# A change to a kernel

A Trainium2 kernel in Tile for eight cores. Each change is traced through the code before it is run; then its result is given, and at the end why.

## The inputs

From the reference program:

~~~python
D_MODEL = 1024
BATCH = 1
SEQ = 512
DEPTH = 1
CTX_LEN = 256
GRID_W = 64
EPS = 1e-6
CHUNK = 128
A_GROUPS = 8
A_WIDTH = 1024
A_GROUP_DIM = A_WIDTH // A_GROUPS
N_HEADS = 16
N_KV_HEADS = 4
HEAD_DIM = 64
B_WIDTH = N_HEADS * HEAD_DIM
KV_WIDTH = N_KV_HEADS * HEAD_DIM
WINDOW = 128
BLOCK = 128
ROPE_BASE = 10000.0
N_EXPERTS = 16
CAPACITY_FACTOR = 2
D_EXPERT = 2048
OFF_U = 0
OFF_VA = OFF_U + A_WIDTH
OFF_Q = OFF_VA + A_WIDTH
OFF_K = OFF_Q + B_WIDTH
OFF_VB = OFF_K + KV_WIDTH
OFF_GATE = OFF_VB + KV_WIDTH
IN_COLS = OFF_GATE + 2 * D_MODEL
kernel_name = "hybrid_gmlp_window_gqa_ec_moe_dit"
_drawn_inputs = setup_float32
def setup_float32(seed: int = 0) -> dict:
    key = jax.random.key(0)
    ks = jax.random.split(key, 24)
    f32 = jnp.float32
    D = D_MODEL
    def nrm(k, shape, s):
        return jax.random.normal(k, shape, f32) * s
    return {
        "x": nrm(ks[0], (BATCH, SEQ, D), 1.0),
        "c": nrm(ks[1], (BATCH, D), 1.0),
        "ctx": nrm(ks[2], (BATCH, CTX_LEN, D), 1.0),
        "c_ctx": nrm(ks[3], (D,), 1.0),
        "w_ada": nrm(ks[4], (DEPTH, D, 6 * D), 0.3 * D ** -0.5),
        "b_ada": nrm(ks[5], (DEPTH, 6 * D), 0.02),
        "norm1_g": 1.0 + nrm(ks[6], (DEPTH, D), 0.05),
        "w_in": nrm(ks[7], (DEPTH, D, IN_COLS), D ** -0.5),
        "b_merge_gate": nrm(ks[8], (DEPTH, 2 * D), 0.02),
        "gmlp_ln_g": 1.0 + nrm(ks[9], (DEPTH, A_WIDTH), 0.05),
        "gmlp_ln_b": nrm(ks[10], (DEPTH, A_WIDTH), 0.02),
        "w_spatial": nrm(ks[11], (DEPTH, A_GROUPS, CHUNK, CHUNK), CHUNK ** -0.5),
        "b_spatial": nrm(ks[12], (DEPTH, A_GROUPS, CHUNK), 0.02),
        "attn_sink": nrm(ks[13], (DEPTH, N_HEADS), 0.5),
        "w_proj_a": nrm(ks[14], (DEPTH, A_WIDTH, D), A_WIDTH ** -0.5),
        "w_proj_b": nrm(ks[15], (DEPTH, B_WIDTH, D), B_WIDTH ** -0.5),
        "w_out": nrm(ks[16], (DEPTH, D, D), D ** -0.5),
        "norm2_g": 1.0 + nrm(ks[17], (DEPTH, D), 0.05),
        "w_router": nrm(ks[18], (DEPTH, D, N_EXPERTS), D ** -0.5),
        "w_exp_gate": nrm(ks[19], (DEPTH, N_EXPERTS, D, D_EXPERT), D ** -0.5),
        "w_exp_up": nrm(ks[20], (DEPTH, N_EXPERTS, D, D_EXPERT), D ** -0.5),
        "w_exp_down": nrm(ks[21], (DEPTH, N_EXPERTS, D_EXPERT, D), D_EXPERT ** -0.5),
        "final_g": 1.0 + nrm(ks[22], (D,), 0.05),
    }
def setup_float32(seed=0):
    import zlib
    import numpy as np
    out = dict(_drawn_inputs(seed))
    spreads = {}
    factors = {'ctx': 8.0,
     'c_ctx': 6.148,
     'b_ada': 5.619,
     'norm1_g': 8.0,
     'b_merge_gate': 8.0,
     'gmlp_ln_g': 8.0,
     'gmlp_ln_b': 8.0,
     'b_spatial': 8.0,
     'attn_sink': 8.0,
     'w_proj_b': 3.535,
     'norm2_g': 8.0}
    for name, (base, spread) in spreads.items():
        noise = np.random.default_rng([zlib.crc32(name.encode()), seed]).standard_normal(out[name].shape)
        drawn = base * np.exp(spread * noise) if base else spread * noise
        out[name] = __import__('jax').numpy.asarray(drawn.astype(out[name].dtype))
    for name, factor in factors.items():
        out[name] = (out[name] * factor).astype(out[name].dtype)
    return out
def setup_inputs():
    return {k: jnp.asarray(v).astype(jnp.bfloat16) for k, v in setup_float32(0).items()}
~~~

## The kernel

This version passes the check below.

~~~python
import numpy as np
import ml_dtypes
import concourse.bass as bass
from concourse import mybir
BF = mybir.dt.bfloat16
F32 = mybir.dt.float32
F16 = mybir.dt.float16
ACT = mybir.ActivationFunctionType
ALU = mybir.AluOpType
AX = mybir.AxisListType
GROUPS = [list(range(8))]
EPS = 1e-6
def input_shard_spec():
    a = ("core_a", "core_b", "hbm")
    return {
        "w_ada": (None, None, a),
        "b_ada": (None, a),
        "w_spatial": (None, a, None, None),
        "b_spatial": (None, a, None),
        "gmlp_ln_g": (None, a),
        "gmlp_ln_b": (None, a),
        "attn_sink": (None, a),
        "w_exp_gate": (None, a, None, None),
        "w_exp_up": (None, a, None, None),
        "w_exp_down": (None, a, None, None),
    }
def _consts():
    p = np.arange(128)
    q = np.arange(128)
    ident = (p[:, None] == q[None, :]).astype(np.float32)
    maskp = np.where(q[None, :] >= p[:, None], 0.0, -1e30).astype(np.float32)
    maskn = np.where(q[None, :] <= p[:, None], 0.0, -1e30).astype(np.float32)
    tri = (q[None, :] > p[:, None]).astype(np.float32)
    iota = np.broadcast_to(np.arange(64, dtype=np.float32)[None], (128, 64))
    fold = (p[:, None] % 64 == q[None, :] % 64).astype(np.float32)
    cb = np.concatenate([ident, maskp, maskn, tri, iota, fold], axis=1)
    dim = 32
    fr = 10000.0 ** (-np.arange(0, dim, 2, dtype=np.float32) / dim)
    j = p % 64
    is_row = j < 32
    f = fr[j % 16][:, None]
    sg = np.where(j % 32 < 16, -1.0, 1.0)[:, None]
    rows = np.arange(8)[None, :]
    cols = np.arange(64)[None, :]
    ca = np.where(is_row[:, None], np.cos(rows * f), 1.0)
    cbm = np.where(is_row[:, None], 1.0, np.cos(cols * f))
    sa = np.where(is_row[:, None], sg * np.sin(rows * f), 1.0)
    sb = np.where(is_row[:, None], 1.0, sg * np.sin(cols * f))
    jc = (p % 64)[:, None]
    cf = np.concatenate([ca, cbm, sa, sb, jc], axis=1).astype(np.float32)
    sel = np.zeros((8, 128, 4, 64), np.float32)
    for r in range(8):
        for m in range(64):
            t = 64 * r + m
            sel[r, t % 128, t // 128, m] = 1.0
    return (cb.astype(ml_dtypes.bfloat16), cf,
            sel.reshape(8, 128, 256).astype(ml_dtypes.bfloat16))
def kernel(tc, ins, outs):
    nc = tc.nc
    cb_np, cf_np, sel_np = _consts()
    cb_d = nc.inline_tensor(cb_np, name="const_b")
    cf_d = nc.inline_tensor(cf_np, name="const_f")
    sel_d = nc.inline_tensor(sel_np, name="const_sel")
    pid_sp = nc.sync.partition_id()
    pid_v = nc.vector.partition_id()
    def ag(out_t, in_t, rearrange=False):
        with tc.collective(replica_groups=GROUPS, shared_outs=[out_t], sems=1) as cc:
            (r,) = cc.sems
            if rearrange:
                inc = cc.remote_dma_broadcast_einops(out_t, in_t, remote_sem=r, rearrange="R p S f -> S p R f")
            else:
                inc = cc.remote_dma_broadcast_einops(out_t, in_t, remote_sem=r, repeat="R p f -> S p R f")
            cc.wait_inc(r, inc, acquire=[out_t])
    mm = nc.tensor.matmul
    dma = nc.sync.dma_start
    def gated(d, g):
        if g is not None:
            tc.add_manual_dep(d.ins, g.ins.name, mybir.DependencyInfo(mybir.DependencyClass.Sync, mybir.DependencyReason.DATA))
    from contextlib import ExitStack
    with ExitStack() as es:
        pool = es.enter_context(tc.sbuf_pool(name="main", bufs=1))
        wpool = es.enter_context(tc.sbuf_pool(name="wts", bufs=13))
        ps = es.enter_context(tc.psum_pool(name="ps", bufs=4))
        ps2 = es.enter_context(tc.psum_pool(name="ps2", bufs=2))
        rows_t = pool.tile([32, 128], BF, name="rows_t")
        cb = pool.tile([128, cb_np.shape[1]], BF, name="cb")
        bada = pool.tile([1, 768], BF, name="bada", tag="dg")
        x_t = pool.tile([128, 6, 1024], BF, name="x_t", tag="s2")
        xin = ins["x"][0].rearrange("(i p) d -> p i d", p=128)
        wada = pool.tile([128, 8, 768], BF, name="wada", tag="s1")
        wain = ins["w_ada"][0].rearrange("(k p) f -> p k f", p=128)
        adma = nc.scalar.dma_start
        dma(out=wada[:, 0:4], in_=wain[:, 0:4])
        adma(out=rows_t[0:8, :], in_=ins["c"][0].rearrange("(k p) -> k p", p=128))
        adma(out=rows_t[8:16, :], in_=ins["c_ctx"].rearrange("(k p) -> k p", p=128))
        adma(out=rows_t[16:24, :], in_=ins["norm1_g"][0].rearrange("(k p) -> k p", p=128))
        adma(out=rows_t[24:32, :], in_=ins["norm2_g"][0].rearrange("(k p) -> k p", p=128))
        adma(out=cb[:], in_=cb_d[:, :])
        adma(out=bada[:], in_=ins["b_ada"][:, :])
        dma(out=wada[:, 4:8], in_=wain[:, 4:8])
        dma(out=x_t[:, 0:2, :], in_=xin[:, 0:2, :])
        dma(out=x_t[:, 2:4, :], in_=xin[:, 2:4, :])
        cf = pool.tile([128, 145], F32, name="cf")
        dma(out=cf[:], in_=cf_d[:, :])
        snk = pool.tile([1, 2], BF, name="snk")
        dma(out=snk[:], in_=ins["attn_sink"][:, :])
        wsp = pool.tile([128, 128], BF, name="wsp")
        dma(out=wsp[:], in_=ins["w_spatial"][0, 0])
        bsp = pool.tile([1, 128], BF, name="bsp")
        dma(out=bsp[:], in_=ins["b_spatial"][0])
        lng = pool.tile([128, 2, 128], BF, name="lng")
        dma(out=lng[:, 0, :], in_=ins["gmlp_ln_g"][0].partition_broadcast(128))
        dma(out=lng[:, 1, :], in_=ins["gmlp_ln_b"][0].partition_broadcast(128))
        gr = []
        for g in range(2):
            t = pool.tile([1, 128], BF, name=f"gr{g}")
            dma(out=t[:], in_=ins["b_merge_gate"][:, bass.ds(pid_sp * 128 + 1024 * g, 128)])
            gr.append(t)
        wg, wu, wd = {}, {}, {}
        order = []
        for c in range(4):
            for n, st in (("w_exp_gate", wg), ("w_exp_up", wu)):
                for e in range(2):
                    order.append((n, st, e, c))
        for dc in (0, 2, 1, 3):
            for e in range(2):
                order.append(("w_exp_down", wd, e, dc))
        spare = {11: "s1", 12: "s3"}
        halves = []
        def mk(idx, n, st, e, c, kh):
            def go(gate):
                if kh == 0:
                    wp_, kw = (pool, {"tag": spare[idx]}) if idx in spare else (wpool, {})
                    st[e, c] = wp_.tile([128, 16, 256] if n == "w_exp_down" else [128, 8, 512], BF, name="wchunk", **kw)
                t = st[e, c]
                cw = t.shape[2]
                kn = t.shape[1] // 2
                src = ins[n][0, e].rearrange("(k p) f -> p k f", p=128)[:, kn * kh:kn * kh + kn, cw * c:cw * c + cw]
                gated(dma(out=t[:, kn * kh:kn * kh + kn], in_=src), gate)
            return go
        for idx, (n, st, e, c) in enumerate(order):
            halves += [mk(idx, n, st, e, c, 0), mk(idx, n, st, e, c, 1)]
        halves[-2], halves[-3] = halves[-3], halves[-2]
        halves = iter(halves)
        def wload(cnt, gate):
            for _ in range(cnt):
                next(halves)(gate)
        ident = cb[:, 0:128]
        maskp = cb[:, 128:256]
        maskn = cb[:, 256:384]
        tri = cb[:, 384:512]
        iota = cb[:, 512:576]
        foldb = cb[:, 576:704]
        ident16 = pool.tile([128, 128], F16, name="ident16")
        nc.vector.tensor_copy(ident16[:], ident)
        ident16 = ident16[:]
        identf = pool.tile([128, 128], F32, name="identf")
        nc.gpsimd.tensor_copy(identf[:], ident)
        foldf = pool.tile([128, 128], F32, name="foldf")
        nc.gpsimd.tensor_copy(foldf[:], foldb)
        ones = pool.tile([128, 128], BF, name="ones")
        nc.vector.memset(ones[:], 1.0)
        onesf = pool.tile([128, 128], F32, name="onesf")
        nc.vector.memset(onesf[:], 1.0)
        mh = pool.tile([128, 1], F32, name="mh")
        nc.vector.memset(mh[:], -0.5)
        NOSYNC = mybir.DependencyInfo(mybir.DependencyClass.NoSync, mybir.DependencyReason.DATA)
        def warm(n, lhs, src, after=None):
            pd = ps2.tile([128, 512], F32, name="b")
            for j in range(n):
                d = mm(pd[:], lhs, src, start=True, stop=True)
                if j == 0 and after is not None:
                    tc.add_manual_dep(d.ins, after.ins.name, NOSYNC)
        pr = ps.tile([128, 32], BF, name="a")
        nc.tensor.transpose(pr[:], rows_t[:], ident[0:32, 0:32])
        colsT = pool.tile([128, 32], F32, name="colsT")
        nc.vector.tensor_copy(colsT[:], pr[:])
        th = pool.tile([128, 16], F32, name="th")
        nc.scalar.activation(th[:], colsT[:, 0:16], ACT.Tanh, scale=0.5)
        nc.vector.tensor_scalar(th[:], th[:], 0.5, 0.5, ALU.mult, ALU.add)
        sc = pool.tile([128, 8, 2], F16, name="sc")
        nc.vector.tensor_tensor(sc[:], th[:].rearrange("p (a k) -> p k a", a=2), colsT[:, 0:16].rearrange("p (a k) -> p k a", a=2), ALU.mult)
        ssx = pool.tile([128, 6], F32, name="ssx")
        junk = pool.tile([128, 1024], BF, name="junk")
        junk2 = pool.tile([128, 1024], BF, name="junk2", tag="t3")
        rsx = pool.tile([128, 6], F32, name="rsx")
        xs = pool.tile([128, 4, 128], BF, name="xs")
        Dg = pool.tile([128, 6, 128], F16, name="Dg", tag="dg")
        def stats(lo, hi):
            for i in range(lo, hi):
                if i % 2 == 0:
                    nc.scalar.activation(junk[:], x_t[:, i, :], ACT.Square, accum_out=ssx[:, i:i + 1])
                else:
                    nc.vector.scalar_tensor_tensor(junk2[:], x_t[:, i, :], 1.0, x_t[:, i, :], ALU.mult, ALU.mult, accum_out=ssx[:, i:i + 1])
            nc.vector.tensor_scalar(rsx[:, lo:hi], ssx[:, lo:hi], 1.0 / 1024, EPS, ALU.mult, ALU.add)
            nc.gpsimd.tensor_tensor(rsx[:, lo:hi], rsx[:, lo:hi], mh[:, 0:1].to_broadcast([128, hi - lo]), ALU.pow)
            for i in range(lo, hi):
                nc.vector.tensor_scalar(Dg[:, i, :], ident16, rsx[:, i:i + 1], None, ALU.mult)
        pm = ps2.tile([128, 2, 512], F32, name="b")
        for kh in range(2):
            for j in range(6):
                o = pm[:, kh, 2 * j:2 * j + 2]
                for k in range(4 * kh, 4 * kh + 4):
                    mm(o, wada[:, k, 128 * j:128 * j + 128], sc[:, k, :], start=k == 4 * kh, stop=kh == 0 and k == 3)
                if kh == 1:
                    mm(o, bada[0:1, 128 * j:128 * j + 128], ones[0:1, 0:2], start=False, stop=True)
        warm(18, ident, wada[:, 7, 0:512])
        modl = pool.tile([128, 12], F32, name="modl")
        nc.vector.tensor_copy(modl[:], pm[:, 0, 0:12])
        g_mod = nc.vector.tensor_tensor(modl[:], modl[:], pm[:, 1, 0:12], ALU.add)
        modg = pool.tile([128, 8, 12], F32, name="modg")
        ag(modg[:], modl[:])
        stats(0, 4)
        pxk = {}
        def xT(k):
            pxk[k] = ps.tile([128, 512], F32, name="a")
            for i in range(4):
                mm(pxk[k][:, 128 * i:128 * i + 128], x_t[:, i, 128 * k:128 * k + 128], Dg[:, i, :], start=True, stop=True)
        win = pool.tile([128, 8, 832], BF, name="win", tag="s3")
        wi = ins["w_in"][0].rearrange("(k p) f -> p k f", p=128)
        kvh = pid_sp // 2
        gated(dma(out=x_t[:, 4:6, :], in_=ins["ctx"][0].rearrange("(i p) d -> p i d", p=128)), g_mod)
        gated(dma(out=win[:, :, 128:256], in_=wi[:, :, bass.ds(pid_sp * 128 + 1024, 128)]), g_mod)
        dma(out=win[:, :, 256:320], in_=wi[:, :, bass.ds(kvh * 64 + 3328, 64)])
        dma(out=win[:, :, 320:448], in_=wi[:, :, bass.ds(pid_sp * 128 + 2048, 128)])
        dma(out=win[:, :, 448:512], in_=wi[:, :, bass.ds(kvh * 64 + 3072, 64)])
        dma(out=win[:, :, 0:128], in_=wi[:, :, bass.ds(pid_sp * 128, 128)])
        dma(out=win[:, :, 576:704], in_=wi[:, :, bass.ds(pid_sp * 128 + 3584, 128)])
        dma(out=win[:, :, 704:832], in_=wi[:, :, bass.ds(pid_sp * 128 + 4608, 128)])
        nc.vector.tensor_copy(xs[:], x_t[:, 0:4, bass.ds(pid_v * 128, 128)])
        mod = modg[:].rearrange("p r (j a) -> p (r j) a", a=2)
        gs1 = pool.tile([128, 8, 2], F32, name="gs1")
        for a in range(2):
            nc.vector.scalar_tensor_tensor(gs1[:, :, a], mod[:, 8:16, a], 1.0, colsT[:, 16:24], ALU.add, ALU.mult)
        sh1 = pool.tile([128, 8, 2], F32, name="sh1")
        nc.vector.tensor_copy(sh1[:], mod[:, 0:8, :])
        hT = pool.tile([128, 8, 768], F16, name="hT", tag="s4")
        for k in range(8):
            xT(k)
            if k % 2:
                g_h = nc.vector.tensor_scalar(hT[:, k, 0:512], pxk[k][:], gs1[:, k, 0:1], sh1[:, k, 0:1], ALU.mult, ALU.add)
            else:
                nc.scalar.activation(hT[:, k, 0:512], pxk[k][:], ACT.Identity, scale=gs1[:, k, 0:1], bias=sh1[:, k, 0:1])
        def ctx_T():
            stats(4, 6)
            for k in range(8):
                if k % 4 == 0:
                    pcc = ps2.tile([128, 4, 256], F32, name="b")
                for i in range(2):
                    mm(pcc[:, k % 4, 128 * i:128 * i + 128], x_t[:, 4 + i, 128 * k:128 * k + 128], Dg[:, 4 + i, :], start=True, stop=True)
                if k % 2:
                    nc.scalar.activation(hT[:, k, 512:768], pcc[:, k % 4, :], ACT.Identity, scale=gs1[:, k, 1:2], bias=sh1[:, k, 1:2])
                else:
                    nc.vector.tensor_scalar(hT[:, k, 512:768], pcc[:, k % 4, :], gs1[:, k, 1:2], sh1[:, k, 1:2], ALU.mult, ALU.add)
        ctab = pool.tile([128, 512], F32, name="ctab", tag="ctab")
        stab = pool.tile([128, 512], F32, name="stab", tag="t3")
        for t, o in ((ctab, 0), (stab, 72)):
            nc.gpsimd.tensor_tensor(t[:].rearrange("p (a b) -> p a b", a=8),
                                    cf[:, o:o + 8].unsqueeze(2).to_broadcast([128, 8, 64]),
                                    cf[:, o + 8:o + 72].unsqueeze(1).to_broadcast([128, 8, 64]), ALU.mult)
        vga = pool.tile([128, 4, 128], F32, name="vga", tag="t5")
        vat = pool.tile([128, 6, 64], F16, name="vat")
        st2 = pool.tile([128, 8], F32, name="st2")
        for i in range(4):
            pv = ps.tile([128, 192], F32, name="a")
            for k in range(8):
                mm(pv[:], hT[:, k, 128 * i:128 * i + 128], win[:, k, 128:320], start=k == 0, stop=k == 7)
            nc.scalar.activation(vga[:, i, :], pv[:, 0:128], ACT.Gelu_apprx_tanh, accum_out=st2[:, i:i + 1])
            nc.vector.tensor_copy(vat[:, i, :], pv[:, 128:192])
            g_st = nc.vector.scalar_tensor_tensor(junk[:, 0:128], vga[:, i, :], 1.0, vga[:, i, :], ALU.mult, ALU.mult, accum_out=st2[:, 4 + i:5 + i])
        stg = pool.tile([128, 8, 8], F32, name="stg")
        ag(stg[:], st2[:])
        wp3 = pool.tile([128, 3, 8, 128], BF, name="wp3", tag="wp")
        wpa, wpb, wo = wp3[:, 0], wp3[:, 1], wp3[:, 2]
        wrf = pool.tile([128, 8, 16], BF, name="wrf")
        sel = pool.tile([128, 4, 64], BF, name="sel")
        fg = pool.tile([128, 512], BF, name="fg")
        wrx = pool.tile([128, 16], BF, name="wrx")
        for t, n in ((wpa, "w_proj_a"), (wpb, "w_proj_b"), (wo, "w_out")):
            gated(dma(out=t, in_=ins[n][0].rearrange("(k p) f -> p k f", p=128)[:, :, bass.ds(pid_sp * 128, 128)]), g_st)
        dma(out=wrf[:], in_=ins["w_router"][0].rearrange("(k p) e -> p k e", p=128))
        dma(out=wrx[:], in_=ins["w_router"][0][bass.ds(pid_sp * 128, 128), :])
        dma(out=sel[:].rearrange("p a b -> p (a b)"), in_=sel_d[bass.ds(pid_sp, 1), :, :].rearrange("a p f -> (a p) f"))
        dma(out=fg[0:64, :], in_=ins["final_g"][0:512].partition_broadcast(64))
        dma(out=fg[64:128, :], in_=ins["final_g"][512:1024].partition_broadcast(64))
        wload(10, g_st)
        d_k = nc.vector.tensor_copy(win[:, :, 512:576], win[:, :, 448:512])
        tc.add_manual_dep(d_k.ins, g_st.ins.name, mybir.DependencyInfo(mybir.DependencyClass.NoSync, mybir.DependencyReason.DATA))
        ctx_T()
        perm16 = pool.tile([128, 128], F16, name="perm16")
        i4 = ident16.rearrange("p (g h i) -> p g h i", h=2, i=16)
        p4 = perm16[:].rearrange("p (g h i) -> p g h i", h=2, i=16)
        nc.gpsimd.tensor_copy(p4[:, :, 0, :], i4[:, :, 1, :])
        nc.gpsimd.tensor_copy(p4[:, :, 1, :], i4[:, :, 0, :])
        qT = pool.tile([128, 512], F16, name="qT")
        kT = pool.tile([128, 768], F16, name="kT")
        raw = {}
        for nm_, c0, s_ in (("q", 320, 0.125), ("k", 448, 1.0)):
            p1 = ps.tile([128, 512], F32, name="a")
            for k in range(8):
                mm(p1[:], win[:, k, c0:c0 + 128], hT[:, k, 0:512], start=k == 0, stop=k == 7)
            r16 = pool.tile([128, 512], F16, name=f"r16{nm_}", tag=f"gR{nm_}")
            nc.scalar.activation(r16[:], p1[:], ACT.Copy, scale=s_)
            t1 = pool.tile([128, 512], F32, name="rt1", tag="t1" + nm_)
            nc.vector.scalar_tensor_tensor(t1[:], p1[:], s_, ctab[:], ALU.mult, ALU.mult)
            raw[nm_] = (r16, t1)
        pk = ps.tile([128, 256], F32, name="a")
        for k in range(8):
            mm(pk[:], win[:, k, 448:576], hT[:, k, 512:768], start=k == 0, stop=k == 7)
        for nm_, dst in (("q", qT[:]), ("k", kT[:, 0:512])):
            r16, t1 = raw[nm_]
            p2 = ps.tile([128, 512], F32, name="a")
            mm(p2[:], perm16[:], r16[:], start=True, stop=True)
            t2 = pool.tile([128, 512], F32, name="rt2", tag="t2")
            nc.vector.tensor_tensor(t2[:], p2[:], stab[:], ALU.mult)
            nc.vector.tensor_tensor(dst, t1[:], t2[:], ALU.add)
        nc.scalar.copy(kT[:, 512:768], pk[:])
        for i in range(2):
            pv = ps.tile([128, 64], F32, name="a")
            for k in range(8):
                mm(pv[:], hT[:, k, 512 + 128 * i:640 + 128 * i], win[:, k, 256:320], start=k == 0, stop=k == 7)
            nc.vector.tensor_copy(vat[:, 4 + i, :], pv[:])
        uT = pool.tile([128, 512], F16, name="uT")
        gat = [pool.tile([128, 512], F16, name=f"gt{g}", tag=f"gt{g}") for g in range(2)]
        fst = {}
        def fill(j):
            f, part = j // 2, j % 2
            if part == 0:
                fst[f] = ps.tile([128, 512], F32, name="a")
            o = fst[f]
            c0 = (0, 576, 704)[f]
            for k in range(4 * part, 4 * part + 4):
                mm(o[:], win[:, k, c0:c0 + 128], hT[:, k, 0:512], start=k == 0, stop=f == 0 and k == 7)
            if part == 1:
                if f == 0:
                    nc.scalar.activation(uT[:], o[:], ACT.Gelu_apprx_tanh)
                else:
                    g = f - 1
                    mm(o[:], gr[g][0:1, :], ones[0:1, 0:1].to_broadcast([1, 512]), start=False, stop=True)
                    nc.scalar.activation(gat[g][:], o[:], ACT.Tanh, scale=0.5)
                    nc.vector.tensor_scalar(gat[g][:], gat[g][:], 0.5, 0.5, ALU.mult, ALU.add)
        fill(0)
        fill(1)
        st = pool.tile([128, 8], F32, name="st")
        nc.vector.tensor_reduce(st[:], stg[:].rearrange("p r f -> p f r"), AX.X, ALU.add)
        nc.vector.tensor_scalar(st[:], st[:], 1.0 / 1024, None, ALU.mult)
        mu2 = pool.tile([128, 4], F32, name="mu2")
        nc.vector.tensor_tensor(mu2[:], st[:, 0:4], st[:, 0:4], ALU.mult)
        var = pool.tile([128, 4], F32, name="var")
        nc.vector.tensor_tensor(var[:], st[:, 4:8], mu2[:], ALU.subtract)
        nc.vector.tensor_scalar(var[:], var[:], 0.0, EPS, ALU.max, ALU.add)
        nc.gpsimd.tensor_tensor(var[:], var[:], mh[:, 0:1].to_broadcast(list(var.shape)), ALU.pow)
        vn = pool.tile([128, 4, 128], F32, name="vn", tag="t2")
        for i in range(4):
            nc.vector.tensor_scalar(vn[:, i, :], vga[:, i, :], st[:, i:i + 1], var[:, i:i + 1], ALU.subtract, ALU.mult)
        vnb = pool.tile([128, 4, 128], F16, name="vnb", tag="dg")
        nc.gpsimd.tensor_tensor(vn[:], vn[:], lng[:, 0:1, :].to_broadcast([128, 4, 128]), ALU.mult)
        nc.gpsimd.tensor_tensor(vnb[:], vn[:], lng[:, 1:2, :].to_broadcast([128, 4, 128]), ALU.add)
        pw = ps.tile([128, 128], BF, name="a")
        nc.tensor.transpose(pw[:], wsp[:], ident)
        wspT = pool.tile([128, 128], BF, name="wspT")
        nc.vector.tensor_copy(wspT[:], pw[:])
        ya = pool.tile([128, 512], BF, name="ya", tag="ya")
        yag = pool.tile([128, 8, 512], BF, name="yag", tag="s1")
        def spatial():
            px = ps.tile([128, 512], F32, name="a")
            for i in range(4):
                mm(px[:, 128 * i:128 * i + 128], vnb[:, i, :], wspT[:], start=True, stop=False)
                mm(px[:, 128 * i:128 * i + 128], ones[0:1, :], bsp[0:1, :], start=False, stop=True)
            nc.vector.tensor_tensor(ya[:], px[:], uT[:], ALU.mult)
            ag(yag[:], ya[:])
        yb = pool.tile([128, 512], BF, name="yb", tag="yb")
        ybg = pool.tile([128, 2, 8, 256], BF, name="ybg", tag="s2")
        apool = es.enter_context(tc.sbuf_pool(name="attn", bufs=2))
        its = [(n, h) for n in range(4) for h in range(2)]
        Ss, Ps, po = {}, {}, {}
        def loc_of(n):
            return [m for m in (n - 1, n, n + 1) if 0 <= m < 4]
        def stA(it):
            n, h = its[it]
            hs = slice(64 * h, 64 * h + 64)
            S = ps2.tile([128, 1024], F32, name="b")
            Ss[it] = S
            loc = loc_of(n)
            base = 512 - 128 * len(loc)
            m0_, m1_ = loc[0], loc[-1]
            mk = [(base + 128 * bi, maskp if m < n else maskn) for bi, m in enumerate(loc) if m != n]
            mm(S[:, base:512], qT[hs, 128 * n:128 * n + 128], kT[hs, 128 * m0_:128 * m1_ + 128], start=True, stop=False)
            for j, (cs, mt) in enumerate(mk):
                mm(S[:, cs:cs + 128], ident, mt, start=False, stop=j == len(mk) - 1)
            mm(S[:, 512:768], qT[hs, 128 * n:128 * n + 128], kT[hs, 512:768], start=True, stop=True)
            mm(S[:, 768:769], ones[0:1, :], snk[0:1, h:h + 1], start=True, stop=True)
        def stB(it):
            n, h = its[it]
            S = Ss[it]
            base = 512 - 128 * len(loc_of(n))
            nk = 768 - base
            nm = apool.tile([128, 1], F32, name="nm")
            g = nc.vector.tensor_reduce(nm[:], S[:, base:769], AX.X, ALU.max, negate=True)
            if it == 4:
                wload(5, g)
            P = apool.tile([128, 642], F16, name="P")
            rs = apool.tile([128, 1], F32, name="rs")
            nc.scalar.activation(P[:, 0:nk + 1], S[:, base:769], ACT.Exp, bias=nm[:], accum_out=rs[:])
            Ps[it] = (P, rs)
        def stC(it):
            n, h = its[it]
            hs = slice(64 * h, 64 * h + 64)
            loc = loc_of(n)
            nk = 256 + 128 * len(loc)
            P, rs = Ps[it]
            if h == 0:
                po[n] = ps.tile([128, 128], F32, name="a")
            nc.vector.reciprocal(rs[:], rs[:])
            nc.vector.tensor_scalar(P[:, 0:nk], P[:, 0:nk], rs[:], None, ALU.mult)
            nb = nk // 128
            pT = ps.tile([128, 640], F16, name="a")
            for b in range(nb):
                nc.tensor.transpose(pT[:, 128 * b:128 * b + 128], P[:, 128 * b:128 * b + 128], ident16)
            PT = apool.tile([128, 640], F16, name="PT")
            nc.scalar.copy(PT[:, 0:nk], pT[:, 0:nk])
            vidx = loc + [4, 5]
            for b in range(nb):
                mm(po[n][hs, :], vat[:, vidx[b], :], PT[:, 128 * b:128 * b + 128], start=b == 0, stop=b == nb - 1)
            if h == 1:
                nc.vector.tensor_copy(yb[:, 128 * n:128 * n + 128], po[n][:])
        gs2 = pool.tile([128, 8], F32, name="gs2")
        sh2 = pool.tile([128, 8], F32, name="sh2")
        sh2b = pool.tile([128, 8], F16, name="sh2b")
        g1d = pool.tile([128, 128], F32, name="g1d")
        g1c = pool.tile([128, 1], F32, name="g1c")
        g1b = pool.tile([128, 1, 128], F32, name="g1b")
        wo16 = wo.bitcast(F16)
        g2b = pool.tile([128, 1024], F16, name="g2b")
        wrs = pool.tile([128, 16], F16, name="wrs")
        gs2c = pool.tile([128, 1], F32, name="gs2c")
        cst = pool.tile([128, 1, 16], F32, name="cst")
        def prep1():
            nc.vector.scalar_tensor_tensor(gs2[:], mod[:, 32:40, 0], 1.0, colsT[:, 24:32], ALU.add, ALU.mult)
            nc.vector.tensor_copy(sh2[:], mod[:, 24:32, 0])
            nc.vector.tensor_copy(sh2b[:], mod[:, 24:32, 0])
            nc.vector.tensor_copy(g1c[:], mod[:, bass.ds(pid_v + 16, 1), 0])
            nc.vector.tensor_scalar(g1d[:], identf[:], g1c[:], None, ALU.mult)
            pg1 = ps.tile([128, 128], F32, name="a")
            mm(pg1[:], onesf[:], g1d[:], start=True, stop=True)
            nc.vector.tensor_copy(g1b[:, 0, :], pg1[:])
            nc.gpsimd.tensor_tensor(wo16, wo, g1b[:].to_broadcast([128, 8, 128]), ALU.mult)
        def prep2():
            nc.vector.tensor_copy(gs2c[:], gs2[:, bass.ds(pid_v, 1)])
            nc.vector.tensor_scalar(wrs[:], wrx[:], gs2c[:], None, ALU.mult)
            pcst = ps.tile([128, 16], F32, name="a")
            for k in range(8):
                mm(pcst[:], sh2b[:, k:k + 1].to_broadcast([128, 128]), wrf[:, k, :], start=k == 0, stop=k == 7)
            nc.vector.tensor_copy(cst[:, 0, :], pcst[:])
        def prep3():
            for hf in range(2):
                pg2 = ps.tile([128, 512], F32, name="a")
                for kk in range(4):
                    k = 4 * hf + kk
                    g2d = apool.tile([128, 128], F32, name="g2d")
                    nc.gpsimd.tensor_scalar(g2d[:], identf[:], mod[:, 40 + k, 0:1], None, ALU.mult)
                    mm(pg2[:, 128 * kk:128 * kk + 128], onesf[:], g2d[:], start=True, stop=True)
                nc.scalar.copy(g2b[:, 512 * hf:512 * hf + 512], pg2[:])
        def two(bufs, emit0, emit1, mid=lambda: None):
            with tc.collective(replica_groups=GROUPS, shared_outs=[o for o, _ in bufs], sems=2) as cc:
                r0, r1 = cc.sems
                emit0()
                i0 = cc.remote_dma_broadcast_einops(bufs[0][0], bufs[0][1], remote_sem=r0, repeat="R p f -> S p R f")
                emit1()
                i1 = cc.remote_dma_broadcast_einops(bufs[1][0], bufs[1][1], remote_sem=r1, repeat="R p f -> S p R f")
                cc.wait_inc(r0, i0, acquire=[bufs[0][0]])
                mid()
                cc.wait_inc(r1, i1, acquire=[bufs[1][0]])
        stA(0)
        stA(1)
        stB(0)
        mg = pool.tile([128, 512], F16, name="mg", tag="dg")
        mgg = pool.tile([128, 2, 8, 256], F16, name="mgg", tag="s3")
        def attn(lo, hi):
            for it in range(lo, hi):
                if it + 1 < 8:
                    stB(it + 1)
                if it + 2 < 8:
                    stA(it + 2)
                if it < 4:
                    fill(2 + it)
                stC(it)
                if it == 4:
                    prep1()
                if it == 5:
                    prep2()
        attn(0, 2)
        spatial()
        attn(2, 4)
        two([(ybg[:, h], yb[:, 256 * h:256 * h + 256]) for h in range(2)], lambda: None, lambda: attn(4, 8))
        tm = [pool.tile([128, 256], F32, name=f"tm{j}", tag=("gRk", "t2")[j]) for j in range(2)]
        def merge(half):
            cs = slice(256 * half, 256 * half + 256)
            pa = ps.tile([128, 256], F32, name="a")
            pb = ps.tile([128, 256], F32, name="a")
            for k in range(8):
                mm(pa[:], wpa[:, k, :], yag[:, k, cs], start=k == 0, stop=k == 7)
            for k in range(8):
                mm(pb[:], wpb[:, k, :], ybg[:, half, k, :], start=k == 0, stop=k == 7)
            g0 = nc.vector.tensor_tensor(tm[0][:], pa[:], gat[0][:, cs], ALU.mult)
            nc.vector.tensor_tensor(tm[1][:], pb[:], gat[1][:, cs], ALU.mult)
            g1_ = nc.vector.tensor_tensor(mg[:, cs], tm[0][:], tm[1][:], ALU.add)
            wload(*((1, g0) if half == 0 else (2, g1_)))
        two([(mgg[:, h], mg[:, 256 * h:256 * h + 256]) for h in range(2)], lambda: merge(0), lambda: merge(1))
        x1s = pool.tile([128, 512], F16, name="x1s")
        x1g = pool.tile([128, 8, 512], F16, name="x1g", tag="s4")
        lgl = pool.tile([128, 68], F32, name="lgl")
        lgg = pool.tile([128, 8, 68], F32, name="lgg", tag="t1q")
        x1T = pool.tile([128, 512], F16, name="x1T", tag="gRq")
        plg = ps.tile([128, 64], F32, name="a")
        for half in range(2):
            cs = slice(256 * half, 256 * half + 256)
            px1 = ps.tile([128, 256], F32, name="a")
            for i in range(2):
                for k in range(8):
                    mm(px1[:, 128 * i:128 * i + 128], mgg[:, half, k, 128 * i:128 * i + 128], wo16[:, k, :], start=k == 0, stop=k == 7)
            nc.vector.tensor_tensor(x1s[:, cs], px1[:], xs[:, 2 * half:2 * half + 2, :].rearrange("p a b -> p (a b)"), ALU.add)
            pxt = ps.tile([128, 256], F16, name="a")
            for i in range(2):
                c2 = slice(256 * half + 128 * i, 256 * half + 128 * i + 128)
                nc.tensor.transpose(pxt[:, 128 * i:128 * i + 128], x1s[:, c2], ident16)
                nc.scalar.activation(junk[:, 0:128], x1s[:, c2], ACT.Square, accum_out=lgl[:, 64 + 2 * half + i:65 + 2 * half + i])
            nc.vector.tensor_copy(x1T[:, cs], pxt[:])
            for i in range(2):
                j = 2 * half + i
                mm(plg[:, 16 * j:16 * j + 16], x1T[:, 128 * j:128 * j + 128], wrs[:], start=True, stop=True)
        nc.vector.tensor_copy(lgl[:, 0:64], plg[:])
        warm(14, ident16, x1T[:])
        lg = pool.tile([128, 68], F32, name="lg")
        rs2 = pool.tile([128, 4], F32, name="rs2")
        def rhead():
            g_lg = nc.vector.tensor_reduce(lg[:], lgg[:].rearrange("p r f -> p f r"), AX.X, ALU.add)
            wload(48 - 18, g_lg)
            nc.vector.tensor_scalar(rs2[:], lg[:, 64:68], 1.0 / 1024, EPS, ALU.mult, ALU.add)
            nc.gpsimd.tensor_tensor(rs2[:], rs2[:], mh[:, 0:1].to_broadcast(list(rs2.shape)), ALU.pow)
        two([(lgg[:], lgl[:]), (x1g[:], x1s[:])], lambda: None, lambda: None, rhead)
        aff = pool.tile([128, 4, 16], F32, name="aff")
        l4 = lg[:, 0:64].rearrange("p (i e) -> p i e", e=16)
        nc.vector.tensor_tensor(aff[:], l4, rs2[:].unsqueeze(2).to_broadcast([128, 4, 16]), ALU.mult)
        nc.vector.tensor_tensor(aff[:], aff[:], cst[:].to_broadcast([128, 4, 16]), ALU.add)
        am = pool.tile([128, 4], F32, name="am")
        nc.vector.tensor_reduce(am[:], aff[:], AX.X, ALU.max)
        nc.vector.tensor_tensor(aff[:], aff[:], am[:].unsqueeze(2).to_broadcast([128, 4, 16]), ALU.subtract)
        nc.scalar.activation(aff[:], aff[:], ACT.Exp)
        asum = pool.tile([128, 4], F32, name="asum")
        nc.vector.tensor_reduce(asum[:], aff[:], AX.X, ALU.add)
        nc.vector.reciprocal(asum[:], asum[:])
        ao = pool.tile([128, 4, 2], F32, name="ao")
        nc.vector.tensor_tensor(ao[:], aff[:, :, bass.ds(pid_v * 2, 2)], asum[:].unsqueeze(2).to_broadcast([128, 4, 2]), ALU.mult)
        sil = pool.tile([128, 1], F32, name="sil")
        nc.scalar.activation(sil[:], ao[:, 0, 0:1], ACT.Silu)
        tie = pool.tile([128, 128], F32, name="tie")
        nc.gpsimd.tensor_scalar(tie[:], tri, 1.1754944e-38, -1.1754944e-38, ALU.mult, ALU.add)
        rks = pool.tile([128, 2, 4], F32, name="rks")
        P1 = pool.tile([128, 4, 2, 64], F16, name="P1", tag="gt0")
        Pw = pool.tile([128, 4, 2, 64], F16, name="Pw", tag="gt1")
        G = pool.tile([128, 2, 4, 512], BF, name="G", tag="s2")
        Rr = []
        for e in range(2):
            pR = ps.tile([128, 512], F32, name="a")
            for i in range(4):
                g_R = mm(pR[:, 128 * i:128 * i + 128], ao[:, i, e:e + 1].to_broadcast([128, 128]), identf[:], start=True, stop=True)
            r = pool.tile([128, 512], F32, name=f"R{e}", tag=f"t1{'qk'[e]}")
            nc.scalar.copy(r[:], pR[:])
            Rr.append(r)
        warm(10, ident16, x1T[:], g_R)
        for e in range(2):
            r = Rr[e]
            for i in range(4):
                s_ = ao[:, i, e:e + 1]
                d0, d1 = 128 * i, 128 * i + 128
                nc.vector.scalar_tensor_tensor(G[:, e, i, d0:d1], r[:, d0:d1], s_, tie[:], ALU.subtract, ALU.is_le)
                if i > 0:
                    nc.vector.tensor_scalar(G[:, e, i, 0:d0], r[:, 0:d0], s_, None, ALU.is_lt)
                if i < 3:
                    nc.vector.tensor_scalar(G[:, e, i, d1:512], r[:, d1:512], s_, None, ALU.is_le)
            prk = ps.tile([128, 4], F32, name="a")
            for j in range(4):
                for i in range(4):
                    g_k = mm(prk[:, j:j + 1], G[:, e, i, 128 * j:128 * j + 128], ones[:, 0:1], start=i == 0, stop=i == 3)
            nc.scalar.copy(rks[:, e, :], prk[:])
            if e == 0:
                warm(6, ident16, x1T[:], g_k)
            else:
                warm(3, ident16, x1T[:], g_k)
            for i in range(4):
                nc.vector.tensor_scalar(P1[:, i, e, :], iota, rks[:, e, i:i + 1], rs2[:, i:i + 1], ALU.is_equal, ALU.mult)
        x1v = x1g[:].rearrange("p r (i c) -> p i r c", i=4)
        xeT = pool.tile([128, 8, 128], F16, name="xeT", tag="t1k")
        for hf in range(2):
            px = ps.tile([128, 4, 128], F32, name="a")
            for kk in range(4):
                k = 4 * hf + kk
                for i in range(4):
                    mm(px[:, kk, :], x1v[:, i, k, :], P1[:, i].rearrange("p a b -> p (a b)"), start=i == 0, stop=i == 3)
                if k % 2:
                    g_xe = nc.vector.tensor_scalar(xeT[:, k, :], px[:, kk, :], gs2[:, k:k + 1], sh2[:, k:k + 1], ALU.mult, ALU.add)
                else:
                    nc.scalar.activation(xeT[:, k, :], px[:, kk, :], ACT.Identity, scale=gs2[:, k:k + 1], bias=sh2[:, k:k + 1])
        PwT = pool.tile([128, 512], F16, name="PwT", tag="ya")
        def late1():
            for e in range(2):
                for i in range(4):
                    d = nc.vector.tensor_scalar(Pw[:, i, e, :], iota, rks[:, e, i:i + 1], ao[:, i, e:e + 1], ALU.is_equal, ALU.mult)
                    tc.add_manual_dep(d.ins, g_xe.ins.name, NOSYNC)
            pq = ps.tile([128, 512], F16, name="a")
            for i in range(4):
                nc.tensor.transpose(pq[:, 128 * i:128 * i + 128], Pw[:, i].rearrange("p a b -> p (a b)"), ident16)
            nc.vector.tensor_copy(PwT[:], pq[:])
        pz = {}
        def late2():
            pz[0] = ps2.tile([128, 2, 512], F32, name="b")
            for q in range(2):
                for i in range(4):
                    for ch in range(2):
                        mm(pz[0][64 * ch:64 * ch + 64, q, 0:256], sel[:, i, :], x1v[:, i, 4 * ch + 2 * q:4 * ch + 2 * q + 2, :], start=i == 0, stop=False)
        hh = pool.tile([128, 16, 128], BF, name="hh", tag="wp")
        hst = {}
        def gate_up(c):
            pg = ps.tile([128, 512], F32, name="a")
            pu = ps.tile([128, 512], F32, name="a")
            for o, w in ((pg, wg), (pu, wu)):
                for k in range(8):
                    for e in range(2):
                        mm(o[64 * e:64 * e + 64, :], xeT[:, k, 64 * e:64 * e + 64], w[e, c][:, k, :], start=k == 0, stop=k == 7)
            sg = pool.tile([128, 512], F32, name=f"sg{c}", tag=("ctab", "t2")[c % 2])
            nc.scalar.activation(sg[:], pg[:], ACT.Silu)
            hst[c] = apool.tile([128, 512], BF, name="hst", tag="P")
            nc.vector.tensor_tensor(hst[c][:], sg[:], pu[:], ALU.mult)
        def h_t(c):
            pt = ps.tile([128, 512], BF, name="a")
            for f in range(4):
                nc.tensor.transpose(pt[:, 128 * f:128 * f + 128], hst[c][:, 128 * f:128 * f + 128], ident)
            return nc.scalar.copy(hh[:, 4 * c:4 * c + 4, :].rearrange("p a b -> p (a b)"), pt[:])
        for c in range(4):
            if c == 2:
                prep3()
            gate_up(c)
            if c > 0:
                h_t(c - 1)
            if c == 0:
                late1()
            if c == 1:
                late2()
        g_hh = h_t(3)
        epsc = pool.tile([128, 1], F32, name="epsc")
        nc.vector.memset(epsc[:], EPS)
        d = nc.scalar.activation(sil[:], epsc[:], ACT.Sqrt)
        tc.add_manual_dep(d.ins, g_hh.ins.name, NOSYNC)
        yr = pool.tile([128, 2, 8, 256], BF, name="yr", tag="s3")
        x2g = pool.tile([128, 512], F32, name="x2g", tag="t5")
        ysb = pool.tile([128, 4, 256], BF, name="ysb", tag="t1q")
        ysend = pool.tile([128, 2, 8, 256], BF, name="ysend", tag="s2")
        ssf = pool.tile([128, 2], F32, name="ssf")
        pys = {}
        def down(dc, khs=(0, 1)):
            if 0 in khs:
                pys[dc] = ps.tile([128, 256], F32, name="a")
            py = pys[dc]
            for k in range(8 * khs[0], 8 * khs[-1] + 8):
                for e in range(2):
                    mm(py[64 * e:64 * e + 64, :], hh[:, k, 64 * e:64 * e + 64], wd[e, dc][:, k, :], start=k == 0, stop=k == 15)
            if 1 in khs:
                nc.vector.tensor_tensor(ysb[:, dc, :], py[:], g2b[:, 256 * dc:256 * dc + 256], ALU.mult)
        def combine(q, chs):
            hs = slice(64 * chs[0], 64 * chs[-1] + 64)
            for s2 in range(4):
                pc = ps.tile([128, 2, 256], F32, name="a")
                for s in range(2):
                    S = 2 * s2 + s
                    for ch in chs:
                        g = mm(pc[64 * ch:64 * ch + 64, s, :], PwT[:, 64 * S:64 * S + 64], ysb[:, 2 * ch + q, :], start=True, stop=True)
                if s2 % 2:
                    nc.vector.tensor_copy(ysend[hs, q, 2 * s2:2 * s2 + 2, :], pc[hs])
                else:
                    nc.scalar.copy(ysend[hs, q, 2 * s2:2 * s2 + 2, :], pc[hs])
            return g
        parts = [(0, (0, 1)), (1, (0,)), (1, (1,))]
        sl = [slice(64 * c[0], 64 * c[-1] + 64) for _, c in parts]
        with tc.collective(replica_groups=GROUPS, shared_outs=[yr[s, q] for (q, _), s in zip(parts, sl)], sems=3) as cc:
            z = pz[0]
            def send(j):
                q, s = parts[j][0], sl[j]
                return cc.remote_dma_broadcast_einops(yr[s, q], ysend[s, q], remote_sem=cc.sems[j], rearrange="R p S f -> S p R f")
            def recv(j, inc):
                q, s = parts[j][0], sl[j]
                cc.wait_inc(cc.sems[j], inc, acquire=[yr[s, q]])
            def total(j):
                q = parts[j][0]
                for r in range(8):
                    for ch in parts[j][1]:
                        h = slice(64 * ch, 64 * ch + 64)
                        g = mm(z[h, q, 0:256], ident[h, h], yr[h, q, r, :], start=False, stop=r == 7)
                if j != 1:
                    cq = slice(256 * q, 256 * q + 256)
                    nc.scalar.activation(junk[:, 0:256], z[:, q, 0:256], ACT.Square, accum_out=ssf[:, q:q + 1])
                    nc.vector.tensor_tensor(x2g[:, cq], z[:, q, 0:256], fg[:, cq], ALU.mult)
                return g
            down(0)
            down(2)
            down(1, (0,))
            combine(0, (0, 1))
            i0_ = send(0)
            down(1, (1,))
            down(3, (0,))
            combine(1, (0,))
            i1_ = send(1)
            recv(0, i0_)
            recv(1, i1_)
            down(3, (1,))
            g_c = combine(1, (1,))
            i2_ = send(2)
            recv(2, i2_)
        total(0)
        total(1)
        g_t = total(2)
        pss = ps.tile([128, 1], F32, name="a")
        for q in range(2):
            d = mm(pss[:], foldf[:], ssf[:, q:q + 1], start=q == 0, stop=q == 1)
            tc.add_manual_dep(d.ins, g_t.ins.name, NOSYNC)
        rf = pool.tile([128, 1], F32, name="rf")
        nc.scalar.activation(rf[:], pss[:], ACT.Sqrt, scale=1.0 / 1024, bias=epsc[:])
        nc.vector.reciprocal(rf[:], rf[:])
        of = pool.tile([128, 512], BF, name="of", tag="yb")
        og = pool.tile([128, 2, 8, 256], BF, name="og", tag="s4")
        nc.vector.tensor_scalar(of[:, 0:256], x2g[:, 0:256], rf[:], None, ALU.mult)
        nc.scalar.activation(of[:, 256:512], x2g[:, 256:512], ACT.Copy, scale=rf[:])
        two([(og[:, h], of[:, 256 * h:256 * h + 256]) for h in range(2)], lambda: None, lambda: None)
        ov = outs[0][0].rearrange("(r p) (h q c) -> q h p r c", p=64, h=2, q=2)
        for q in range(2):
            for ch in range(2):
                (nc.sync if ch == 0 else nc.scalar).dma_start(out=ov[q, ch], in_=og[64 * ch:64 * ch + 64, q])
~~~

## The check

Each version is built for the chip and then run in the instruction-level simulator with its race detector on. The run must end, and the outputs must be finite and agree with the reference within bounds. A version can fail by a data race, a semaphore race, a deadlock, NaN or inf, wrong values, a read of memory that it has not written, or a refusal by the build. The simulator fills memory that was never written with NaN and refuses most reads of bytes that still belong to an earlier tile. Tile gives a tile its slot at its first write; tiles of one tag take their slots in the order in which the code first writes them, while other ready work may be reordered; a deadlock over slots is found when the kernel is built.

## Change 1, to the kernel above

~~~diff
--- before.py
+++ after.py
@@ -125,7 +125,7 @@
         for dc in (0, 2, 1, 3):
             for e in range(2):
                 order.append(("w_exp_down", wd, e, dc))
-        spare = {11: "s1", 12: "s3"}
+        spare = {11: "s1", 12: "s3", 15: "s2", 16: "s4"}
         halves = []
         def mk(idx, n, st, e, c, kh):
             def go(gate):
@@ -458,7 +458,7 @@
                 for kk in range(4):
                     k = 4 * hf + kk
                     g2d = apool.tile([128, 128], F32, name="g2d")
-                    nc.gpsimd.tensor_scalar(g2d[:], identf[:], mod[:, 40 + k, 0:1], None, ALU.mult)
+                    nc.vector.tensor_scalar(g2d[:], identf[:], mod[:, 40 + k, 0:1], None, ALU.mult)
                     mm(pg2[:, 128 * kk:128 * kk + 128], onesf[:], g2d[:], start=True, stop=True)
                 nc.scalar.copy(g2b[:, 512 * hf:512 * hf + 512], pg2[:])
         def two(bufs, emit0, emit1, mid=lambda: None):
@@ -493,6 +493,7 @@
         spatial()
         attn(2, 4)
         two([(ybg[:, h], yb[:, 256 * h:256 * h + 256]) for h in range(2)], lambda: None, lambda: attn(4, 8))
+        prep3()
         tm = [pool.tile([128, 256], F32, name=f"tm{j}", tag=("gRk", "t2")[j]) for j in range(2)]
         def merge(half):
             cs = slice(256 * half, 256 * half + 256)
@@ -535,7 +536,7 @@
         rs2 = pool.tile([128, 4], F32, name="rs2")
         def rhead():
             g_lg = nc.vector.tensor_reduce(lg[:], lgg[:].rearrange("p r f -> p f r"), AX.X, ALU.add)
-            wload(48 - 18, g_lg)
+            wload(30 - 18, g_lg)
             nc.vector.tensor_scalar(rs2[:], lg[:, 64:68], 1.0 / 1024, EPS, ALU.mult, ALU.add)
             nc.gpsimd.tensor_tensor(rs2[:], rs2[:], mh[:, 0:1].to_broadcast(list(rs2.shape)), ALU.pow)
         two([(lgg[:], lgl[:]), (x1g[:], x1s[:])], lambda: None, lambda: None, rhead)
@@ -638,8 +639,6 @@
                 nc.tensor.transpose(pt[:, 128 * f:128 * f + 128], hst[c][:, 128 * f:128 * f + 128], ident)
             return nc.scalar.copy(hh[:, 4 * c:4 * c + 4, :].rearrange("p a b -> p (a b)"), pt[:])
         for c in range(4):
-            if c == 2:
-                prep3()
             gate_up(c)
             if c > 0:
                 h_t(c - 1)
@@ -647,6 +646,7 @@
                 late1()
             if c == 1:
                 late2()
+                wload(18, None)
         g_hh = h_t(3)
         epsc = pool.tile([128, 1], F32, name="epsc")
         nc.vector.memset(epsc[:], EPS)
~~~

### Trace

1. The hunks in order.
   - `spare` gains `15: "s2"` and `16: "s4"`. This touches two bufs=1 tags of `main` and the demand on the 13 `wts` slots.
   - In `prep3` the `g2d` multiply moves from gpsimd to vector.
   - `prep3()` is called after the `yb` exchange; it touches `g2d`, `pg2` (tag "a") and `g2b`.
   - `rhead` loads `30 - 18` halves instead of `48 - 18`.
   - The `c == 2` call of `prep3()` goes.
   - `wload(18, None)` comes after `late2()` at c == 1.

2. Do the half counts still add up? `order` has 16 gate/up chunks (0 to 15) and 8 down chunks (16 to 23), so 48 halves. The calls take 10 + 5 + 1 + 2 + 12 + 18 = 48. After `rhead` 30 halves are out, which is chunks 0 to 14 whole. The swap of `halves[-2]` and `halves[-3]` makes entry 45 chunk 23's first half and entry 46 chunk 22's second half, and chunk 22's first half is entry 44, so each tile exists before its second half. With gate None, `if g is not None` skips the dependency. Counts agree.

3. Is each `st[e, c]` filled before it is looked up? `gate_up(2)` uses chunks 8 to 11 and `gate_up(3)` uses 12 to 15. Chunk 15 is `wu[1, 3]`, loaded at c == 1, two trips before its read. Chunk 16 is `wd[0, 0]`, first read in `down(0)`. All names exist in time.

4. Can the `wts` slots deadlock? Chunks 0 to 10, 13 and 14 make exactly 13 tiles, so `rhead` waits for no slot there. Chunks 11 and 12 take s1 and s3 after `yag` and `mgg`, both last read before `rhead`. The late load puts chunks 17 to 23, seven tiles, into slots released by chunks 0 to 6. Chunks 0 to 3 are read by `gate_up(0)` and 4 to 7 by `gate_up(1)`, both written in the code above the load. No cycle.

5. Tag s2: `x_t`, `ybg`, `G`, chunk 15, `ysend`. Does anything read `G` after chunk 15 is first written? Its last readers are the `prk` matmuls, before `xeT`; `late1` reads `rks` and `ao`, not `G`. Next, `ysend` is first written in `combine`, after `gate_up(3)`, the last reader of chunk 15. The slot is 6·1024·2 = 12288 bytes against 8192 for the chunk. It closes.

6. Tag s4: `hT`, `x1g`, chunk 16, `og`. This is the tight one: `x1v` is a view of `x1g`, and `late2` still reads it in `mm(pz[0]..., sel[:, i, :], x1v[...])`. Is the load written before that read? No: `late2()` is the line above `wload(18, None)`, so the release of `x1g` depends on nothing behind the load. Chunk 16's reader is `down(0)`, and `og` comes after the final norm.

7. `og` is written by other cores. Could a peer write it while this core's `down(0)` still reads chunk 16? `two` declares it in `shared_outs`, through the collective that guards earlier shared outputs against local tenants, such as `yr` over chunk 12 in s3. Independently, each core's `of` follows `total(2)`, which needs every core's third `ysend` part, made from `ysb` after `down(0)` on that core. So the data chain alone orders a peer's write after that read.

8. Could the SP queue stall on itself? The late loads wait on the `prk` matmuls, `late2`, and gate/up matmuls of c = 0 and 1. Those use chunks 0 to 7, whose loads were requested earlier. None waits for a later load.

9. `prep3` early: `mod[:, 40 + k, 0:1]` is `modg`, gathered at the start and kept under its own tag. `identf` and `onesf` are written in the setup. `g2b` has its own tag and is next read in `down`, so nothing overwrites it. No new tile appears, so space does not grow there.

10. Is the vector form legal? Input and output are fp32 in SBUF, and the scalar is an fp32 [128, 1] operand, which the Trainium skill's VectorE page allows at its own dtype. All start at partition 0, so its quadrant hazard does not arise. The product is the same, so `g2b` keeps its values.

11. PSUM: `pg2` is [128, 512] fp32, one bank. At the new place `po`, `pT` and `fst` have had their last reads written; `plg` is not begun. Two `pg2` tiles, then `pa` and `pb`, need at most four slots. Each of the four `mm` per `pg2` has start and stop on its own 128 columns, so clearing bits, which the PSUM page says leaves data alone, harms no unfinished sum. `g2d` rotates over two slots, each released by its matmul. At c == 2 the removed call leaves no wait behind, since Tile derives them from tile accesses.

12. No fault was found. The riskiest new access is chunk 16's DMA into the s4 bytes of `x1g`; it closes because `late2()` stands before `wload(18, None)`. The forecast is a pass, with a small remainder for slot scheduling.

Verdict before the run: it passes the check (chance of passing: 90 in 100).

### Result

The version passed the check.

## Why change 1 passed

A near version deadlocked:

~~~text
concourse.bass_interp.DeadlockException: Deadlock detected!
Tile yr_1433 (needed by I-1438, InstRemoteDMABroadcastHostgenTriggerAnt from kernel.py::684) is waiting for a slot of tag 's3' of pool 'main' (bufs=1); all of that tag's slots are held by wchunk_1019.
Tile G_1077 (needed by I-1103, InstTensorScalarPtr from kernel.py::578) is waiting for a slot of tag 's2' of pool 'main' (bufs=1); all of that tag's slots are held by wchunk_1028.
Tile wchunk_1031 (needed by I-1032, InstDMACopy from kernel.py::139) is waiting for a slot of tag 's4' of pool 'main' (bufs=1); all of that tag's slots are held by x1g_929.
[cut]
~~~

From that version to this one:

~~~diff
--- before.py
+++ after.py
@@ -537,5 +537,5 @@
         def rhead():
             g_lg = nc.vector.tensor_reduce(lg[:], lgg[:].rearrange("p r f -> p f r"), AX.X, ALU.add)
-            wload(48 - 18, g_lg)
+            wload(30 - 18, g_lg)
             nc.vector.tensor_scalar(rs2[:], lg[:, 64:68], 1.0 / 1024, EPS, ALU.mult, ALU.add)
             nc.gpsimd.tensor_tensor(rs2[:], rs2[:], mh[:, 0:1].to_broadcast(list(rs2.shape)), ALU.pow)
@@ -647,4 +647,5 @@
             if c == 1:
                 late2()
+                wload(18, None)
         g_hh = h_t(3)
         epsc = pool.tile([128, 1], F32, name="epsc")
~~~

The change holds because chunks 15 to 23 are first written at c == 1, after `late2()`. Its riskiest points are the two borrowed tags, `15: "s2"` and `16: "s4"`. Tile serves one tag's tiles in the order of their first writes (a stated rule), and s2 and s4 each have one slot.

With `wload(30 - 18, g_lg)`, `rhead` stops at chunk 14. `G` therefore takes s2 before chunk 15 does, and its last readers, the `prk` matmuls, free it. `x1g` holds s4 until `late2()`, which stands above `wload(18, None)`.

In the near version `rhead` loaded all 30 remaining halves. Chunk 15, the only `wchunk` with tag s2 and so wchunk_1028, took s2 before `G`, and the message shows G_1077 waiting for that slot. Only `gate_up(3)` releases chunk 15. It reads `xeT`, which needs `P1`, which needs `rks`, which is counted from `G`: a closed cycle.

The other two printed lines of the message are likely consequences. wchunk_1031, by its tag chunk 16, waits for `x1g`, whose `xeT` matmuls need `P1`. `yr` waits for s3, held by wchunk_1019, by its tag chunk 12, until `gate_up(3)`.

The late loads close no new cycle: the seven remaining `wts` tiles, chunks 17 to 23, reuse slots of chunks read in `gate_up(0)` and `gate_up(1)`. The near version gave no program, so nothing of it reached a chip.

The trace in hindsight. The forecast was right. Steps 5 and 6 decided it, with step 2's count: 18 + 12 = 30 halves ends at chunk 14, so neither borrowed tag is written before `G` and `late2()` are done with it. Step 4's thirteen and seven tiles recount correctly. No step's conclusion is false.

Step 7 rested partly on a guess: how a collective guards a shared output against a local tenant is not printed. Its reason is also loose: the third part is made from the `ysb` columns that `down(3)` writes, so only the order of the code puts it after `down(0)`. The data chain runs through the first part, since `combine(0, (0, 1))` reads the `ysb` columns that `down(0)` writes. The pass settles, for the build and simulator, the slot doubts of steps 4 to 6, the queue doubt of step 8 and the legality question of step 10.

To carry over. When weight prefetches borrow a single-slot tag, place the first load into it after the first write of the tile that must use the slot first, because where the borrower's release depends on that tile, as chunk 15's does on `G`, the opposite order closes a cycle.
